# Transformer layers with mixture-of-experts over 256 tokens of width 1024

A Trainium2 kernel in Tile, and a series of changes to it. Each change is traced through the code, then its result is given.

The kernel keeps 256 tokens of width 1024 in SBUF and streams most of the weights from DRAM with `nc.sync` into slots of `ring` (3), `ring2` (4) and `ring3` (1). `split` has ScalarE and VectorE cut fp32 values into a high and a low `F32R` part, and TensorE multiplies these into eight PSUM banks under the tags "b" and "g". `Fill` interleaves generator steps, such as the attention chain `chain_s`, with the weight pairs of the large products. Each expert takes up to `CAP` = 64 gathered tokens, and the `For_i` loop between experts 19 and 20 runs experts again for tokens beyond that. The scheduler derives all semaphores from the reads and writes in the order in which the code emits them.

## The inputs

The reference program's inputs, by name, type and shape:

~~~text
x: float32 [1, 256, 1024]
ln_in_g: float32 [1024]
ln_in_b: float32 [1024]
w_in: float32 [1, 1024, 5120]
b_gate: float32 [1, 2048]
lambda_q1: float32 [1, 64]
lambda_k1: float32 [1, 64]
lambda_q2: float32 [1, 64]
lambda_k2: float32 [1, 64]
subln_w: float32 [1, 128]
rel_bias: float32 [1, 8, 257]
w_branch_a: float32 [1, 512, 1024]
w_branch_b: float32 [1, 512, 1024]
w_out: float32 [1, 1024, 1024]
ln1_g: float32 [1, 1024]
ln1_b: float32 [1, 1024]
w_router: float32 [1, 1024, 32]
b_router: float32 [1, 32]
w_exp_in: float32 [1, 32, 1024, 2048]
b_exp_in: float32 [1, 32, 2048]
w_exp_out: float32 [1, 32, 1024, 1024]
b_exp_out: float32 [1, 32, 1024]
ln2_g: float32 [1, 1024]
ln2_b: float32 [1, 1024]
c_2: float32 [1, 1024]
ada_w_2: float32 [2, 1024, 6144]
ada_b_2: float32 [2, 6144]
norm_mix_2: float32 [2, 1024]
norm_mlp_2: float32 [2, 1024]
w_in_ab_2: float32 [1, 1024, 3584]
conv_w_2: float32 [1, 3, 512]
hg_norm_2: float32 [1, 512]
lb_logits_2: float32 [3, 512]
w_out_ab_2: float32 [1, 1024, 1024]
w_qkv_2: float32 [1, 1024, 3072]
q_norm_2: float32 [1, 64]
k_norm_2: float32 [1, 64]
w_out_c_2: float32 [1, 1024, 1024]
mlp_w1_2: float32 [2, 1024, 4096]
mlp_w2_2: float32 [2, 4096, 1024]
~~~

## The kernel

This version passes the check below. Parts that the changes do not touch are left out, as marked.

~~~python
import math
from contextlib import ExitStack, contextmanager
import concourse.bass as bass
import concourse.tile as tile
from concourse import mybir
from concourse.bass import ds
from concourse._compat import with_exitstack
F32 = mybir.dt.float32
F32R = mybir.dt.float32r
I32 = mybir.dt.int32
U32 = mybir.dt.uint32
AF = mybir.ActivationFunctionType
ALU = mybir.AluOpType
AX = mybir.AxisListType
ET = mybir.EngineType
D = 1024
NE = 32
CAP = 64
ALPHA = 2.0 ** 0.25
LAM_INIT = 0.8 - 0.6 * math.exp(0.0)
NEG = -1.0e30
class Fill:
    def __init__(self):
        self.q = []
        self.rate = 1.0
        self.due = 0.0
    def add(self, g):
        self.q.append(g)
    def tick(self):
        self.due += self.rate
        while self.due >= 1.0:
            self.due -= 1.0
            self.one()
    def one(self):
        while self.q:
            try:
                next(self.q[0])
                return True
            except StopIteration:
                self.q.pop(0)
        return False
    def drain(self):
        while self.one():
            pass
        self.due = 0.0
class Spare:
    def __init__(self, first, second):
        self.first, self.second = first, second
# ... lines 49 to 61 left out
):
    nc = tc.nc
    V, S, G, T = nc.vector, nc.scalar, nc.gpsimd, nc.tensor
    PSUM = bass.MemoryType.PSUM
    const = ctx.enter_context(tc.tile_pool(name="const", bufs=1))
    act = ctx.enter_context(tc.tile_pool(name="act", bufs=1))
    ring = ctx.enter_context(tc.tile_pool(name="ring", bufs=3))
    wsp = ctx.enter_context(tc.tile_pool(name="wsp", bufs=2))
    t2 = ctx.enter_context(tc.tile_pool(name="t2", bufs=8))
    accp = ctx.enter_context(tc.tile_pool(name="accp", bufs=5))
    sm = ctx.enter_context(tc.tile_pool(name="sm", bufs=10))
    pp = ctx.enter_context(tc.tile_pool(name="pp", bufs=4, space=PSUM))
    dram = ctx.enter_context(tc.tile_pool(name="dram", bufs=1, space=bass.MemoryType.DRAM))
    def bank(name="bank", tag="b"):
        return pp.tile([128, 512], F32, tag=tag, name=name)
    def tmp(name, n=512, dt=F32):
        return t2.tile([128, 512], dt, tag="t", name=name)[:, :n]
    def small(name, n=32):
        return sm.tile([128, 64], F32, tag="m", name=name)[:, :n]
    def dump(name, ap):
        if dbg is not None and name in dbg:
            nc.sync.dma_start(dbg[name], ap)
    def bc_rows(src, n):
        return bass.AP(tensor=src.tensor, offset=src.offset, ap=[[0, 128], [1, n]])
    def rows_of(src, n, w=128):
        return bass.AP(tensor=src.tensor, offset=src.offset, ap=[[w, n], [1, w]])
    mark = {}
    keep = tc.keep_in_program_order
    fill = Fill()
    p1 = None
    x_tm = act.tile([128, 2, 1024], F32, name="x_tm")
    h1 = act.tile([128, 2, 1024], F32, name="h1")
    bcs = act.tile([128, 2, 1024], F32, name="bcs")
# ... lines 95 to 98 left out
    ident = const.tile([128, 128], F32, name="ident")
# ... lines 100 to 102 left out
    def wload(src, shape_str, pool=None, parts=1, pin=False, **kw):
        s = (pool or ring).tile([128, 4096], F32, tag="w", name="w")
        n = 1
        for d in src.shape[1:]:
            n *= d
        view = s[:, 0:n].rearrange(shape_str, **kw)
        k = src.shape[1] // parts
        for i in range(parts):
            ins = nc.sync.dma_start(view[:, i * k:(i + 1) * k], src[:, i * k:(i + 1) * k])
            mark["SP"] = ins.ins
            if pin:
                tc.keep_in_program_order(ins)
        return view
    def wcols(w, c0, ncol, k0=0, kc=8, pool=None, parts=1, pin=False):
        return wload(w[k0 * 128:(k0 + kc) * 128, c0:c0 + ncol].rearrange("(k p) n -> p k n", p=128),
                     "p (k n) -> p k n", k=kc, pool=pool, parts=parts, pin=pin)
# ... lines 119 to 123 left out
    raw1, raw2, rb = [accp.tile([128, 512], F32, tag="a", name=n) for n in ("raw1", "raw2", "rb")]
# ... lines 125 to 139 left out
    zero = const.tile([128, 1], F32, name="zero")
    V.memset(zero, 0.0)
    mhalf = const.tile([128, 1], F32, name="mhalf")
    V.memset(mhalf, -0.5)
    def rsqrt(dst, src, eps, scale=1.0):
        n = dst.shape[1]
        v, y, u = small("rsq_v", n), small("rsq_y", n), small("rsq_u", n)
        V.tensor_scalar(v, src, scale, eps, op0=ALU.mult, op1=ALU.add)
        V.tensor_scalar(u.bitcast(I32), v.bitcast(I32), 1, None, op0=ALU.arith_shift_right)
        V.tensor_scalar(y.bitcast(I32), u.bitcast(I32), -1.0, 1597463007.0, op0=ALU.mult, op1=ALU.add)
        for i in range(3):
            V.tensor_tensor(u, y, y, op=ALU.mult)
            V.scalar_tensor_tensor(u, v, -0.5, u, op0=ALU.mult, op1=ALU.mult)
            V.scalar_tensor_tensor(dst if i == 2 else y, u, 1.5, y, op0=ALU.add, op1=ALU.mult)
    def rsqrt_g(dst, src, eps, scale=1.0):
        n = dst.shape[1]
        v = small("rsq_v", n)
        V.tensor_scalar(v, src, scale, eps, op0=ALU.mult, op1=ALU.add)
        mark["G"] = G.tensor_tensor(dst, v, mhalf.to_broadcast([128, n]), op=ALU.pow).ins
    def stats(src, t, mv, name):
        st = small(name + "st", 12).rearrange("p (a k) -> p a k", a=2)
        for a in range(2):
            V.bn_stats(st[:, a, :], src[:, a * 512:(a + 1) * 512])
        return V.bn_aggr(mv[:, t, :], st).ins
    def split(hi, lo, src):
        mark["S"] = S.copy(hi, src).ins
        mark["V"] = V.tensor_tensor(lo, src, hi.bitcast(F32), op=ALU.subtract).ins
        return mark["V"]
    def two(a, c):
        return a[:, c:c + 2, :].rearrange("p a t -> p (a t)")
# ... lines 170 to 179 left out
    def evac_affine(xh, xl, g, b, keep=None):
        def f(c, p):
            v = tmp("aff") if keep is None else two(keep, c)
            S.activation(v[:, 0:256], p[:, 0:256], AF.Identity, bias=b[:, c:c + 1], scale=g[:, c:c + 1])
            V.tensor_scalar(v[:, 256:512], p[:, 256:512], g[:, c + 1:c + 2], b[:, c + 1:c + 2],
                            op0=ALU.mult, op1=ALU.add)
            if xh is not None:
                return split(two(xh, c), two(xl, c), v)
        return f
    hold, ready, deferred = [], [], []
    def wsplit(ws, k, n0):
        if ready:
            return ready.pop(0)
        wh = wsp.tile([128, 2, 512], F32R, tag="wh", name="wh")
        wl = wsp.tile([128, 2, 512], F32R, tag="wl", name="wl")
        with ExitStack() as held:
            for ins in hold.pop(0) if hold else ():
                held.enter_context(tc.issue_after(ins))
            split(wh, wl, ws[:, k:k + 2, n0:n0 + 512])
        return wh, wl
    def gemm_a(xh, xl, wk, outs, first=True, last=True):
        n = len(wk)
        for i in range(0, n, 2):
            ws, k, n0, _ = wk[i]
            wh, wl = wsplit(ws, k, n0)
            if i == 2:
                while deferred:
                    deferred.pop(0)()
            for j in range(2):
                a = first and i + j == 0
                z = last and i + j == n - 1
                c = wk[i + j][3]
                for t in range(2):
# ... lines 213 to 216 left out
                    T.matmul(outs[t], ls, wh[:, j, :], start=False, stop=z)
            fill.tick()
    def gemm_b(xh, xl, ws, n0, outs):
        for k in range(0, 8, 2):
            wh, wl = wsplit(ws, k, n0)
            for j in range(2):
                z = k + j == 7
                for m in range(4):
# ... lines 225 to 230 left out
                    last = T.matmul(o, ls, xh[:, k + j, :], start=False, stop=z and m % 2 == 1, skip_group_check=True)
            fill.tick()
        return last.ins
    def whole(ws, n0=0, ks=range(8)):
        return [(ws, k, n0, k) for k in ks]
    def gemm_wide(ah, al, tiles, outs, side=iter(()), done=lambda n, t: None, cut=False):
        for i, (ws, c) in enumerate(tiles):
            if i == len(tiles) - 1:
                gemm_tail(ah, al, ws, c, outs, first=i == 0, done=done, cut=cut)
                return
            for n in range(2):
                gemm_a(ah, al, [(ws, k, 512 * n, c + k) for k in range(4)], outs[n], first=i == 0, last=False)
            next(side, None)
            fill.drain()
    def pieces(n, t, split=True):
        return [slice(0, 256), slice(256, 512)] if split and n == 1 and t == 1 else [slice(0, 512)]
    def gemm_tail(ah, al, ws, c, outs, first=False, done=lambda n, t: None, cut=True):
        for n in range(2):
# ... lines 249 to 254 left out
            for t in range(2):
# ... lines 256 to 263 left out
                if n:
                    done(1, t)
            fill.tick()
    def banks(name):
        return [bank(name, "g") for _ in range(2)]
    st1 = ExitStack()
    st2 = ExitStack()
    ring2 = st2.enter_context(tc.tile_pool(name="ring2", bufs=4, reuse_waits="tile"))
    ring3 = st2.enter_context(tc.tile_pool(name="ring3", bufs=1, reuse_waits="tile"))
    p1 = st1.enter_context(tc.tile_pool(name="p1", bufs=1))
    bias_b0 = p1.tile([128, 5, 256], F32, name="bias")
    xhl = ring2.tile([128, 2, 8, 256], F32R, tag="w", name="xhl")
    ohl = ring2.tile([128, 2, 2, 4, 256], F32R, tag="w", name="ohl")
    qk = ring2.tile([128, 4096], F32, tag="w", name="qk")
    vab = ring2.tile([128, 4096], F32, tag="w", name="vab")
    wa_t1 = ring3.tile([128, 2, 4, 512], F32, tag="w", name="wa")
# ... lines 280 to 282 left out
    def bias_b(h):
        return bias_b0[:, h] if h < 5 else bias_b1[:, h - 5]
# ... lines 285 to 296 left out
    vT0 = const.tile([128, 16], F32, name="vT0")
# ... lines 298 to 303 left out
    def spread(*srcs, eng=nc.sync):
        for i, v in enumerate(srcs):
            n = 2048 // len(srcs)
            eng.dma_start(bflat[:, i * n:(i + 1) * n], bc_rows(v, n))
    slot_i = const.tile([128, 64], F32, name="slot_i")
# ... lines 309 to 319 left out
    def v_block(ws, dst):
        o = banks("vp")
        gemm_a(xh, xl, whole(ws), o)
        for t in range(2):
            S.copy(dst[:, t], o[t])
# ... lines 325 to 327 left out
    with tc.issue_after(first_end):
        vT = const.tile([128, 128], F32, name="vT")
# ... lines 330 to 332 left out
        abT = const.tile([128, 96], F32, name="abT")
# ... lines 334 to 337 left out
    with tc.issue_after(after_v):
# ... lines 339 to 341 left out
        extd = dram.tile([8, 384], F32, name="extd")
# ... lines 343 to 347 left out
    with tc.issue_after(after_v), tc.issue_after(after_s):
        u_lt = const.tile([128, 128], F32, name="u_lt")
        V.tensor_scalar(u_lt, jp[:, 0:128], 0.0, None, op0=ALU.is_gt)
        ones = const.tile([128, 128], F32, name="ones")
# ... lines 352 to 356 left out
    with tc.issue_after(after_v), tc.issue_after(first_move):
        lam = const.tile([128, 1], F32, name="lam")
# ... lines 359 to 364 left out
        sub8 = const.tile([128, 1], F32, name="sub8")
# ... lines 366 to 385 left out
    def chain_a():
# ... lines 387 to 402 left out
        def second(u):
            t, h = u
            s = held.pop(u)
            p = bank("aT")
            for kt in range(t + 1):
# ... lines 408 to 411 left out
        def third(u):
            t, h = u
            s, aT = held.pop(u)
            o = bank("oa")
            for kt in range(t + 1):
                T.matmul(o[:, 0:128], aT[:, kt * 128:(kt + 1) * 128], vA[:, kt, h * 128:(h + 1) * 128],
                         start=kt == 0, stop=kt == t)
            V.tensor_copy(oA[:, t, h * 128:(h + 1) * 128], o[:, 0:128])
            S.activation(s[:, 1, 0:128], o[:, 0:128], AF.Square, accum_out=ss[t][:, h:h + 1])
        def fin(t):
# ... lines 422 to 430 left out
            split(ohl[:, 0, 0, :, t * 128:(t + 1) * 128], ohl[:, 0, 1, :, t * 128:(t + 1) * 128],
                  v.rearrange("p (h q) -> p h q", h=4))
        for i in range(len(units) + 2):
            if i < len(units):
                first(units[i])
                yield
            if 0 < i <= len(units):
                second(units[i - 1])
            if i > 1:
# ... lines 440 to 446 left out
    def chain_b():
# ... lines 448 to 457 left out
        def second(j, t):
            s = held.pop((j, t))
            nk = 128 * (t + 1)
            if t == 0:
# ... lines 462 to 470 left out
        def third(j, t):
            if t:
                o = bank("ob")
                for c in range(2):
                    h = 2 * j + c
                    T.matmul(o[64 * c:64 * c + 64, 0:256], vB[:, 0, h * 64:(h + 1) * 64], pT[j][c][:, 0, :],
                             start=True, stop=False)
                    T.matmul(o[64 * c:64 * c + 64, 128:256], vB[:, 1, h * 64:(h + 1) * 64], pT[j][c][:, 1, 128:256],
                             start=False, stop=True)
                split(ohl[:, 1, 0, j, :], ohl[:, 1, 1, j, :], o[:, 0:256])
        units = [(j, t) for j in range(4) for t in range(2)]
        for i in range(len(units) + 2):
            if i < len(units):
                first(*units[i])
                yield
            if 0 < i <= len(units):
                second(*units[i - 1])
            if i > 1:
                third(*units[i - 2])
            yield
    silu_c = const.tile([128, 8], F32, name="silu_c")
    modT = [const.tile([128, 48], F32, name=f"modT{l}") for l in range(2)]
    scl = [const.tile([128, 2, 8], F32, name=f"scl{l}") for l in range(2)]
    def ada_pool(pool, kp=4):
        return [lambda i: pool.tile([128, kp, 512], F32, tag="wa", name="wa"), True, kp]
    ada_ring = [lambda i: wa_t1[:, i], True, 4]
    pending = []
    def ada(items, late=True):
# ... lines 499 to 511 left out
        def flush(h):
            if h[1] // 2 in (2, 5):
                pending.append(h)
            else:
                finish(*h)
        def load(l, j, i, pin=False):
# ... lines 518 to 523 left out
            return w
        held, got = [], None
        for n, (l, j, tag) in enumerate(items):
            if len(held) > 2:
                flush(held.pop(0))
            if late and n == len(items) - 1:
                while held:
                    flush(held.pop(0))
                yield
            if got is None:
                got = [load(l, j, i, True) for i in range(2)]
                yield
            kp = ada_ring[2]
            acc = accp.tile([128, 512], F32, tag="a", name="adacc")
            nxt = []
            for i in range(8 // kp):
                g_ = got[i]
                G.tensor_tensor(g_, g_, silu_c[:, kp * i:kp * i + kp, None].to_broadcast([128, kp, 512]), op=ALU.mult)
                if kp == 4:
# ... lines 543 to 548 left out
                if i + 2 < 8 // kp:
                    got.append(load(l, j, i + 2))
                elif ada_ring[1] and n + 1 < len(items):
                    nxt.append(load(*items[n + 1][0:2], i + 2 - 8 // kp))
            got = nxt or None
            held.append((l, j, acc, tag))
            yield
# ... lines 556 to 558 left out
    def finish_rows(last=False):
        if last:
            late_rows.extend(gate_row(*h) for h in drain(iter(())))
        while late_rows:
            late_rows.pop(0)()
    def gate_cols(j):
        return gate[:, j // 6, 512 * (j % 2):512 * (j % 2) + 512]
    def gate_row(l, j, acc, tag):
        p = bank("ada", tag)
        g = gate_cols(j)
        keep(T.matmul(p, ones, acc, start=True, stop=True))
        return lambda: V.tensor_tensor(g, g, p, op=ALU.add)
    def drain_into(side):
        for _ in side:
            pass
    def drain(side):
        drain_into(side)
        taken = list(pending)
        pending.clear()
        return taken
# ... lines 579 to 583 left out
    V.tensor_tensor(silu_c, silu_c, vT[:, 64:72], op=ALU.mult)
    fill.add(chain_a())
    fill.rate = 2.0
    ada0 = ada([(0, j, "g" if j > 3 else "b") for j in range(6)], late=False)
    next(ada0)
# ... lines 589 to 601 left out
    next(ada0, None)
    fill.add(chain_b())
    rr = const.tile([128, 2, 32], F32, name="rr")
    gw = const.tile([128, 2, 32], F32, name="gw")
    cnt = const.tile([128, 32], F32, name="cnt")
    wr = const.tile([128, 8, 32], F32, name="wr")
    brt = const.tile([128, 32], F32, name="brt")
# ... lines 609 to 616 left out
    for i in range(2):
        for n in range(2):
# ... lines 619 to 624 left out
            if i == 0:
                next(ada0)
    fill.drain()
    for i in range(2):
        for t in range(2):
# ... lines 630 to 646 left out
    def evac_plain(c, p):
        split(two(xh, c), two(xl, c), p)
    fm(lambda t, c: mg[:, t, c * 128:(c + 1) * 128], evac_plain, "mT")
    wo = [wcols(w_out[0], 0, 1024, k0=4 * i, kc=4, pool=ring, pin=True) for i in range(2)]
    spread(ln1_g, ln1_b)
    o = [banks("wo") for _ in range(2)]
    def join(n, t):
        V.scalar_tensor_tensor(x_tm[:, t, 512 * n:512 * (n + 1)], x_tm[:, t, 512 * n:512 * (n + 1)], ALPHA, o[n][t],
                               op0=ALU.mult, op1=ALU.add)
# ... lines 656 to 658 left out
    i8 = const.tile([128, 2, 8], U32, name="i8")
    f8 = small("f8", 16).rearrange("p (t k) -> p t k", t=2)
    Mr = const.tile([128, 2, 32], F32R, name="M")
    M = Mr.bitcast(F32)
# ... lines 663 to 666 left out
    bi = accp.tile([128, 512], F32, tag="a", name="bi")
    keep(nc.sync.dma_start(bi, b_exp_in[0].rearrange("e (q n) -> (e q) n", q=4)))
    first_acc = [(bank("pg", "g"), bank("pu", "g")) for _ in range(2)]
    def expert_bias(p, oh, q, pin=lambda i: i, halves=(0, 1)):
        for hv in halves:
            pin(T.matmul(p[64 * hv:64 * hv + 64, :], oh[:, q + hv:q + hv + 1].to_broadcast([128, 64]), bi,
                         start=True, stop=False))
    def first_bias(e, i, halves=(0, 1)):
        expert_bias(first_acc[e][i], ident[:, 4 * e:4 * e + 4], 2 * i, keep, halves)
# ... lines 676 to 707 left out
                                   op0=ALU.is_equal, op1=ALU.add)
    with tc.issue_after(mark["G"]):
        G.tensor_tensor(h1[:, 1], x_tm[:, 1], bcs[:, 0], op=ALU.mult)
        for t in (1, 0):
            G.tensor_tensor(h1[:, t], h1[:, t], bcs[:, 1], op=ALU.add)
    dump("h1", h1)
    dump("lg", lg)
    first_bias(0, 1)
    first_bias(1, 0)
    pr = bank("rank")
    keep(T.matmul(pr[:, 0:64], ur, Mr.rearrange("p t e -> p (t e)"), start=True, stop=False, skip_group_check=True))
    keep(T.matmul(pr[:, 32:64], onr, Mr[:, 0], start=False, stop=False, skip_group_check=True))
    keep(T.matmul(pr[:, 64:96], onr, Mr[:, 0], start=False, stop=False, skip_group_check=True))
    keep(T.matmul(pr[:, 64:96], onr, Mr[:, 1], start=False, stop=True, skip_group_check=True))
    V.scalar_tensor_tensor(rr, pr[:, 0:64].rearrange("p (t e) -> p t e", t=2), 1.0, M, op0=ALU.add, op1=ALU.mult)
    V.tensor_scalar(rr, rr, -1.0, None, op0=ALU.add)
    first_bias(1, 1)
    V.tensor_copy(cnt, pr[:, 64:96])
    st1.close()
    bo = []
    def load_bo():
        for n in range(2):
            bo.append(accp.tile([128, 512], F32, tag="a", name="bo")[0:32])
            nc.gpsimd.dma_start(bo[n], b_exp_out[0, :, 512 * n:512 * (n + 1)])
    n_tile = [0]
    def w_exp(e, only2=False):
        wi = w_exp_in[0, e] if isinstance(e, int) else w_exp_in[0, ds(e, 1)].rearrange("o k n -> (o k) n")
        wo_ = w_exp_out[0, e] if isinstance(e, int) else w_exp_out[0, ds(e, 1)].rearrange("o k n -> (o k) n")
        def pick():
            if only2:
                return ring2
            m = n_tile[0]
            n_tile[0] += 1
            return (ring2, ring, ring2, ring2, ring, ring3, ring, ring2)[m % 8] if m < 119 else (
                ring, ring, ring, ring2, ring2, ring3, ring2, ring2)[(m + 1) % 8]
        def tin(i):
            return wload(wi[i * 256:(i + 1) * 256, :].rearrange("(p r) n -> p r n", r=2), "p (r n) -> p r n", r=2,
                         pool=pick(), pin=not only2 and n_tile[0] <= 8,
                         parts=2 if isinstance(e, int) and e == n_exp - 1 and i > 1 else 1)
        def tout(i):
            return wload(wo_[i * 512:(i + 1) * 512, :].rearrange("(p r) n -> p r n", r=4), "p (r n) -> p r n", r=4,
                         pool=pick(), pin=not only2 and n_tile[0] <= 8,
                         parts=4 if isinstance(e, int) and e == n_exp - 1 and i == 1 else 1)
        def spare():
            src = wi[512:768, :].rearrange("(p r) n -> p r n", r=2)
            a = x_tm.rearrange("p t n -> p (t n)")
            b = [wsp.tile([128, 1024], F32, tag="wl", name="ws") for _ in range(2)]
            keep(nc.sync.dma_start(a, src[:, 0]))
            for q in range(2):
                keep(nc.sync.dma_start(b[q], src[:, 1, 1024 * q:1024 * (q + 1)]))
            return Spare(a, b)
        if isinstance(e, int) and e == 1:
            return [lambda: tin(0), lambda: tin(1), spare, lambda: tin(3)] + [lambda i=i: tout(i) for i in range(2)]
        return [lambda i=i: tin(i) for i in range(4)] + [lambda i=i: tout(i) for i in range(2)]
    def w_all(ld):
        w = [f() for f in ld]
        return w[0:4], w[4:6]
    def gather(rank_aps, pin=lambda i: i):
        n = len(rank_aps)
        xg = wsp.tile([128, 8, 128], F32, tag="wh", name="xg")
        sel = tmp("sel", 256).rearrange("p (t s) -> p t s", t=2)
        for t in range(2):
            for a in range(n):
                mark["sel"] = V.tensor_scalar(sel[:, t, a * 64:(a + 1) * 64], slot_i, rank_aps[a][:, t:t + 1], None,
                                              op0=ALU.is_equal).ins
        w = 64 * n
        for hf in range(2):
            p = bank("xg")
# ... lines 776 to 863 left out
    def facc_init():
        next(ada0, None)
        with tc.issue_after(first_sel):
            for t in range(2):
                V.tensor_scalar(facc[:, t], h1[:, t], ALPHA, None, op0=ALU.mult)
    def ln2_rows():
        for i, v in enumerate((ln2_g, ln2_b)):
            for n in range(2):
                row = tmp("row")[0:1]
                nc.gpsimd.dma_start(row, rows_of(v[512 * n:512 * (n + 1)], 1, 512) if len(v.shape) == 1 else rows_of(v[0:1, 512 * n:512 * (n + 1)], 1, 512))
                p = bank("row")
                T.matmul(p, ones[0:1, :], row, start=True, stop=True)
                S.copy(x_tm[:, i, 512 * n:512 * (n + 1)], p)
# ... lines 877 to 888 left out
    tab = const.tile([128, 2, 16], F32, name="tab")
    ti = const.tile([128, 20], I32, name="ti")
    row_f = const.tile([128, 1], F32, name="row_f")
    lbl = const.tile([128, 2, 4], F32, name="lbl")
    late = ctx.enter_context(tc.tile_pool(name="late", bufs=1, side="right"))
    u_gt = late.tile([128, 128], F32R, name="u_gt")
    zmask = late.tile([128, 128], F32R, name="zmask")
    st_m = ExitStack()
    masks = st_m.enter_context(tc.tile_pool(name="mask", bufs=1, side="right")).tile([128, 5, 128], I32, name="masks")
    def later_consts():
        G.iota(row_f, pattern=[[1, 1]], base=0, channel_multiplier=1, allow_small_or_imprecise_dtypes=True)
        nb = small("nb", 32)
        V.tensor_scalar(nb, cnt, float(CAP), None, op0=ALU.is_gt)
        for m in (2, 3):
            V.scalar_tensor_tensor(nb, cnt, float(m * CAP), nb, op0=ALU.is_gt, op1=ALU.add)
        cum = small("cum", 32)
        V.tensor_tensor_scan(cum, ones[:, 0:32], nb, 0.0, op0=ALU.mult, op1=ALU.add)
        pre = small("pre", 32)
        V.tensor_tensor(pre, cum, nb, op=ALU.subtract)
        ia = tmp("ia").rearrange("p (j e) -> p j e", j=16)
        ib = tmp("ib").rearrange("p (j e) -> p j e", j=16)
        jb = slot_i[:, 0:16, None].to_broadcast([128, 16, 32])
        V.tensor_tensor(ia, jb, pre[:, None, :].to_broadcast([128, 16, 32]), op=ALU.is_ge)
        V.tensor_tensor(ib, jb, cum[:, None, :].to_broadcast([128, 16, 32]), op=ALU.is_lt)
        V.tensor_tensor(ia, ia, ib, op=ALU.mult)
        V.tensor_tensor(ib, ia, slot_i[:, None, 0:32].to_broadcast([128, 16, 32]), op=ALU.mult)
        V.tensor_reduce(tab[:, 0], ib, axis=AX.X, op=ALU.add)
        V.tensor_tensor(ib, ia, pre[:, None, :].to_broadcast([128, 16, 32]), op=ALU.mult)
        V.tensor_reduce(tab[:, 1], ib, axis=AX.X, op=ALU.add)
        V.tensor_tensor(tab[:, 1], slot_i[:, 0:16], tab[:, 1], op=ALU.subtract)
        V.tensor_scalar(tab[:, 1], tab[:, 1], 1.0, float(CAP), op0=ALU.add, op1=ALU.mult)
        V.tensor_copy(ti[:, 0:16], tab[:, 0])
        V.tensor_copy(ti[:, 16:17], cum[:, 31:32])
        jp2 = tmp("jp2", 128, I32)
        G.iota(jp2, pattern=[[1, 128]], base=0, channel_multiplier=-1)
        V.tensor_scalar(u_gt, jp2, 0.0, None, op0=ALU.is_lt)
        V.tensor_scalar(zmask, jp2, 0.0, NEG, op0=ALU.is_le, op1=ALU.mult)
        col = tmp("col", 128, I32)
        G.iota(col, pattern=[[1, 128]], base=0, channel_multiplier=0)
        row_i = small("row_i", 1).bitcast(I32)
        G.iota(row_i, pattern=[[1, 1]], base=0, channel_multiplier=1)
        for i, sh in enumerate((4, 3, 2, 1, 0)):
            ci, ri = tmp("ci", 128, I32), small("ri", 1).bitcast(I32)
            V.tensor_scalar(ci, col, sh, None, op0=ALU.arith_shift_right)
            V.tensor_scalar(ri, row_i, sh, None, op0=ALU.arith_shift_right)
            rf = small("rf", 1)
            V.tensor_copy(rf, ri)
            V.tensor_scalar(masks[:, i, :], ci, rf, None, op0=ALU.is_equal)
        for i in range(4):
            V.tensor_tensor(masks[:, i, :], masks[:, i, :], masks[:, i + 1, :], op=ALU.subtract)
            V.tensor_tensor(masks[:, i, :], masks[:, i, :], u_lt, op=ALU.mult)
        lb = small("lb", 12).rearrange("p (a c) -> p a c", a=3)
        lmx = small("lmx", 4)
        lt = vT[:, 88:100].rearrange("p (a c) -> p a c", a=3)
        V.tensor_tensor(lmx, lt[:, 0], lt[:, 1], op=ALU.max)
        V.tensor_tensor(lmx, lmx, lt[:, 2], op=ALU.max)
        V.tensor_tensor(lb, lt, lmx[:, None, :].to_broadcast([128, 3, 4]), op=ALU.subtract)
        S.activation(lb, lb, AF.Exp)
        lsum = small("lsum", 4)
        V.tensor_tensor(lsum, lb[:, 0], lb[:, 1], op=ALU.add)
        V.tensor_tensor(lsum, lsum, lb[:, 2], op=ALU.add)
        V.reciprocal(lsum, lsum)
        V.tensor_tensor(lbl[:, 0], lb[:, 0], lsum, op=ALU.mult)
        V.tensor_scalar(lbl[:, 1], lbl[:, 0], -1.0, 1.0, op0=ALU.mult, op1=ALU.add)
    sums, xg1 = {}, []
    def after_first():
        with tc.issue_after(mark["up"]):
            xg1.append(gather([rr[:, :, 1]]))
        facc_init()
    def pairs_of(e0, e1, xg, got=None):
        for e in range(e0, e1, 2):
            nxt = None
            for a in range(2):
                ee = e + a
                ld = w_exp(ee)
                if got is not None:
                    w = got + [f() for f in ld[3:]]
                    got = None
                    tin, tout = w[0:4], w[4:6]
                else:
                    tin, tout = w_all(ld)
                if ee == 1:
                    xg = xg1.pop()
                expert(xg, a if e else 0, rr[:, :, ee], gw[:, :, ee], ident[:, 4 * ee:4 * ee + 4], tin, tout,
                       {0: after_first, 2: load_bo, 4: ln2_rows, 6: out_bias}.get(ee), first_acc[ee] if ee < 2 else None,
                       sums if ee == n_exp - 1 else None)
                if a == 0 and e + 2 < n_exp:
                    with tc.issue_after(mark["up"]):
                        nxt = gather([rr[:, :, e + 2 + b] for b in range(2)])
            xg = nxt
            if e == 0:
                later_consts()
        return xg
    xg = pairs_of(0, 20, xg)
    got = [f() for f in w_exp(20)[0:3]]
    with tc.issue_after(mark["SP"]):
        n_over = nc.values_load(ti[0:1, 16:17], min_val=0, max_val=15)
    with tc.For_i(0, n_over, 1) as it:
        eo = nc.values_load(ti[0:1, ds(it, 1)], engines=(ET.SP,), min_val=0, max_val=NE - 1)
        cur = small("cur", 2)
        V.tensor_copy(cur, tab[:, :, ds(it, 1)].rearrange("p a o -> p (a o)"))
        oh = small("oh", 32)
        V.tensor_scalar(oh, slot_i[:, 0:32], cur[:, 0:1], None, op0=ALU.is_equal)
        e4, ohc = small("e4", 4), small("ohc", 4)
        V.tensor_scalar(e4[:, 0:1], cur[:, 0:1], 4.0, None, op0=ALU.mult)
        V.tensor_scalar(e4, slot_i[:, 0:4], e4[:, 0:1], None, op0=ALU.add)
        V.tensor_scalar(ohc, e4, row_f, None, op0=ALU.is_equal)
        sel2 = small("sel2", 64).rearrange("p (t e) -> p t e", t=2)
        rk, gk = small("rk", 2), small("gk", 2)
        for src, dst in ((rr, rk), (gw, gk)):
            V.tensor_tensor(sel2, src, oh[:, None, :].to_broadcast([128, 2, 32]), op=ALU.mult)
            V.tensor_reduce(dst, sel2, axis=AX.X, op=ALU.add)
        V.tensor_scalar(rk, rk, cur[:, 1:2], None, op0=ALU.subtract)
        xo = gather([rk])
        tin, tout = w_all(w_exp(eo, only2=True))
        expert(xo, 0, rk, gk, ohc, tin, tout)
    pairs_of(20, n_exp, xg, got)
    w_ahead = [wcols(w_in_ab_2[0], 2048, 512), wcols(w_in_ab_2[0], 1536, 512), wcols(w_in_ab_2[0], 2560, 512)]
    dump("facc", facc)
    st2.close()
    xr = facc
    st3 = ExitStack()
    p3 = st3.enter_context(tc.tile_pool(name="p3", bufs=1, reuse_waits="tile"))
    xhl = p3.tile([128, 2, 8, 256], F32R, name="xhl3")
    xh, xl = xhl[:, 0], xhl[:, 1]
    def norm_fm(l, i, ws, side, tag="b", rtag="g", order=((0, 0), (0, 1), (1, 0), (1, 1)),
                early=False):
        ss = small("nss", 6).rearrange("p (t n) -> p t n", t=2)
# ... lines 1017 to 1019 left out
        sp = [[wsp.tile([128, 2, 512], F32R, tag=w, name=w) for w in ("wh", "wl")] for _ in range(2)]
# ... lines 1021 to 1023 left out
        if early:
            for q in range(2):
                keep(S.copy(sp[q][0], ws[:, 2 * q:2 * q + 2, 0:512]))
            rows.append(gate_row(*gates.pop(0)))
        for n, t in order:
            if (n, t) == order[2] and not early:
# ... lines 1030 to 1061 left out
        def col(a, c):
            return a[:, c:c + 1]
# ... lines 1064 to 1081 left out
    def mlp(l, last, w_first, items, then=lambda side: None):
        with tc.tile_pool(name="pm", bufs=2, reuse_waits="tile") as pm, tc.tile_pool(name="ram", bufs=2, reuse_waits="tile") as ram:
            ada_ring[:] = ada_pool(ram)
            acc = [[bank("acc") for _ in range(2)] for _ in range(2)]
            def up(f):
# ... lines 1087 to 1091 left out
                hh = pm.tile([128, 2, 4, 256], F32R, tag="hh", name="hh")
# ... lines 1093 to 1114 left out
    p4 = st.enter_context(tc.tile_pool(name="p4", bufs=1, reuse_waits="tile"))
    hq, hk, hb, hE, hM = [p4.tile([128, 4, 256], F32, name=f"fq{i}") for i in range(5)]
    yhl = p4.tile([128, 2, 8, 256], F32R, name="yhl")
    yh, yl = yhl[:, 0], yhl[:, 1]
    vv, sg_ = h1[:, 0].rearrange("p (t n) -> p t n", t=2), h1[:, 1].rearrange("p (t n) -> p t n", t=2)
    AT = p4.tile([128, 2, 4, 128], F32, name="AT")
    A01 = p4.tile([128, 4, 128], F32, name="A01")
    uu = p4.tile([128, 4, 258], F32, name="uu")
    cvs = [p4.tile([128, 512], F32, name=f"cv{m}") for m in range(2)]
    mv = small("ln2mv", 4).rearrange("p (t k) -> p t k", t=2)
    rs = small("ln2r", 2)
    def centre(t):
        for n in range(2):
            cols = slice(512 * n, 512 * (n + 1))
            V.scalar_tensor_tensor(xr[:, t, cols], sums[t, n], mv[:, t, 0:1], x_tm[:, 0, cols], op0=ALU.subtract,
                                   op1=ALU.mult)
# ... lines 1131 to 1144 left out
    ada_ring[:] = ada_pool(st.enter_context(tc.tile_pool(name="ra4", bufs=2, reuse_waits="tile")))
# ... lines 1146 to 1167 left out
    def flat(a):
        return a.rearrange("p h t -> p (h t)")
# ... lines 1170 to 1175 left out
    def upper(a, sz):
        return a.rearrange("p (n s) -> p n s", s=sz)[:, :, sz // 2:]
# ... lines 1178 to 1254 left out
    def hg_cols(c0, name, w=None, wide=False):
# ... lines 1256 to 1261 left out
        return o
    fill.rate = 1.0
    fill.add(chain_h())
    fill.add(chain_out())
    o = hg_cols(2560, "hi", w_ahead[2], wide=True)
    for t in range(2):
# ... lines 1268 to 1292 left out
    o = hg_cols(0, "ab")
    fill.drain()
    for m in range(2):
        V.tensor_tensor(cvs[m], cvs[m], o[m], op=ALU.mult)
# ... lines 1297 to 1305 left out
    def second_norm(side):
        dump("x_l0", xr)
        w = [wcols(w_qkv_2[0], 1024 * i, 512) for i in range(2)]
        norm_fm(1, 0, w[0], side, "g", "b")
        return w
# ... lines 1311 to 1315 left out
    p5 = st.enter_context(tc.tile_pool(name="p5", bufs=1, reuse_waits="tile"))
    vv = h1
    qk5 = p5.tile([128, 2, 2, 512], F32, name="qk5")
    qkT5 = p5.tile([128, 2, 8, 256], F32, name="qkT5")
    ohl5 = p5.tile([128, 2, 8, 256], F32R, name="ohl5")
    io = st_m.enter_context(tc.tile_pool(name="io", bufs=1, side="right")).tile([128, 2, 128], F32R, name="io")
    ident_r, ones_r = io[:, 0], io[:, 1]
    V.tensor_copy(ident_r, ident)
    V.tensor_copy(ones_r, ones)
    zp = st.enter_context(tc.tile_pool(name="zp", bufs=2, reuse_waits="tile"))
    ada_ring[:] = ada_pool(st.enter_context(tc.tile_pool(name="ra5", bufs=2)), 2)
    ada1 = ada([(1, j, "g" if j > 9 else "b") for j in (7, 8, 9, 10, 11)])
    next(ada1, None)
    def qk_half(i, hf):
        wq = wcols(w_qkv_2[0], 1024 * i + 512 * hf, 512) if hf else w_first[i]
        o = banks("qk5")
        gemm_a(xh, xl, whole(wq), o)
        finish_rows(i == 0 and hf == 1)
        def evac():
            for t in range(2):
                S.copy(qk5[:, i, t], o[t])
                sq = tmp("sq")
                S.activation(sq, o[t], AF.Square)
                V.tensor_reduce(ss5[hf][:, i, t], sq.rearrange("p (h d) -> p h d", h=8), axis=AX.X, op=ALU.add)
        deferred.append(evac)
    def v_half(hf):
        wv = wcols(w_qkv_2[0], 2048 + 512 * hf, 512)
        o = banks("v5")
        gemm_a(xh, xl, whole(wv), o)
        for t in range(2):
            S.copy(vv[:, t, 512 * hf:512 * (hf + 1)], o[t])
    ss5 = [small("ss5", 32).rearrange("p (i t h) -> p i t h", i=2, t=2) for _ in range(2)]
    def chain_s(hf):
        yield
        while deferred:
            deferred.pop(0)()
        r5 = small("r5", 32)
        rsqrt(r5, ss5[hf].rearrange("p i t h -> p (i t h)"), 1e-6, 1.0 / 64.0)
        r5 = r5.rearrange("p (i t h) -> p i t h", i=2, t=2)
        for i in range(2):
            for t in range(2):
                q3 = qk5[:, i, t].rearrange("p (h d) -> p h d", h=8)
                V.tensor_tensor(q3, q3, r5[:, i, t, :, None].to_broadcast([128, 8, 64]), op=ALU.mult)
        yield
        for i in range(2):
            def ev(c, p, i=i):
                V.tensor_scalar(two(qkT5[:, i], 4 * hf + c), p, vT[:, 101 + i:102 + i],
                                0.125 if i == 0 else 1.0, op0=ALU.mult, op1=ALU.mult)
            fm(lambda t, c, i=i: qk5[:, i, t, c * 128:(c + 1) * 128], ev, "qkT5", n=4)
            yield
        held = {}
        def first(c):
            Z = zp.tile([128, 2, 384], F32, tag="Z", name="Z")
            E = zp.tile([128, 2, 384], F32, tag="E", name="E")
            L = zp.tile([128, 2, 384], F32, tag="L", name="L")
            pzs = []
            for a in range(2):
                pz = bank("pz")
                q_ = qkT5[64 * a:64 * a + 64, 0, c]
                k_ = qkT5[64 * a:64 * a + 64, 1, c]
                T.matmul(pz[:, 0:256], k_[:, 0:128], q_, start=True, stop=False, skip_group_check=True)
                T.matmul(pz[:, 256:384], k_[:, 128:256], q_[:, 128:256], start=False, stop=False,
                         skip_group_check=True)
                T.matmul(pz.rearrange("p (a k) -> p a k", a=2)[:, :, 0:128], ident_r,
                         zmask[:, None, :].to_broadcast([128, 2, 128]), start=False, stop=True, skip_group_check=True)
                S.activation(E[:, a], pz[:, 0:384], AF.Abs)
                pzs.append(pz)
            S.activation(E, E, AF.Exp, scale=-1.0)
            S.activation(E, E, AF.Ln, bias=1.0)
# ... lines 1385 to 1387 left out
            Lh, Ll = [zp.tile([128, 2, 384], F32R, tag=n[0], name=n) for n in ("Eh", "Ll")]
            split(Lh, Ll, L)
            held[c] = Z, (Lh, Ll)
        def second(c):
            Z, Ls = held[c]
            p0, p1 = [bank("pl").rearrange("p (a k) -> p a k", a=2) for _ in range(2)]
            p1 = p1[:, :, 0:128]
            for i, l in enumerate(Ls):
                T.matmul(p0, u_gt, l[:, :, 0:256], start=i == 0, stop=False, skip_group_check=True)
                T.matmul(p0[:, :, 128:256], ones_r, l[:, :, 256:384], start=False, stop=i == 1, skip_group_check=True)
                T.matmul(p1, u_gt, l[:, :, 256:384], start=i == 0, stop=i == 1, skip_group_check=True)
            V.tensor_tensor(Z[:, :, 0:256], Z[:, :, 0:256], p0, op=ALU.subtract)
            V.tensor_tensor(Z[:, :, 256:384], Z[:, :, 256:384], p1, op=ALU.subtract)
            S.activation(Z, Z, AF.Exp)
        def third(c):
            Z, _ = held.pop(c)
            po = bank("po5")
            for a in range(2):
                h = 2 * c + a
                T.matmul(po[64 * a:64 * a + 64, 0:256], vv[:, 0, h * 64:(h + 1) * 64], Z[:, a, 0:256],
                         start=True, stop=False)
                T.matmul(po[64 * a:64 * a + 64, 128:256], vv[:, 1, h * 64:(h + 1) * 64], Z[:, a, 256:384],
                         start=False, stop=True)
            split(ohl5[:, 0, c], ohl5[:, 1, c], po[:, 0:256])
        for i in range(6):
            if i < 4:
                first(4 * hf + i)
                yield
            if 0 <= i - 1 < 4:
                second(4 * hf + i - 1)
                yield
            if 0 <= i - 2 < 4:
                third(4 * hf + i - 2)
                yield
    fill.rate = 1.42
    qk_half(0, 0)
    next(ada1, None)
    qk_half(1, 0)
    next(ada1, None)
    tc.keep_in_program_order(S.preload_act_table_set("natural_log_exp_and_others"))
    fill.add(chain_s(0))
    v_half(0)
    next(ada1, None)
    qk_half(0, 1)
    next(ada1, None)
    qk_half(1, 1)
    fill.add(chain_s(1))
    v_half(1)
    fill.drain()
    w_first = proj_out(1, ohl5[:, 0], ohl5[:, 1], w_out_c_2[0], (0, 1), ada1)
    st.close()
    st_m.close()
    mlp(1, True, w_first, [])
    st3.close()
_INS = ['x', 'ln_in_g', 'ln_in_b', 'w_in', 'b_gate', 'lambda_q1', 'lambda_k1', 'lambda_q2', 'lambda_k2',
        'subln_w', 'rel_bias', 'w_branch_a', 'w_branch_b', 'w_out', 'ln1_g', 'ln1_b', 'w_router', 'b_router',
        'w_exp_in', 'b_exp_in', 'w_exp_out', 'b_exp_out', 'ln2_g', 'ln2_b', 'c_2', 'ada_w_2', 'ada_b_2',
        'norm_mix_2', 'norm_mlp_2', 'w_in_ab_2', 'conv_w_2', 'hg_norm_2', 'lb_logits_2', 'w_out_ab_2',
        'w_qkv_2', 'q_norm_2', 'k_norm_2', 'w_out_c_2', 'mlp_w1_2', 'mlp_w2_2']
_OUTS = [((1, 256, 1024), 'float32')]
def kernel(**inputs):
    import numpy as _np
    import concourse.bacc as _bacc
    import concourse.tile as _tile
    from concourse import mybir as _mybir
    from concourse.bass_utils import run_bass_kernel_spmd as _run
    nc = _bacc.Bacc("TRN2", target_bir_lowering=False, num_devices=1)
    arrays, args = {}, []
    for name in _INS:
        a = _np.ascontiguousarray(inputs[name])
        arrays[f"in_{name}_dram"] = a
        args.append(nc.dram_tensor(f"in_{name}_dram", a.shape, _mybir.dt.from_np(a.dtype), kind="ExternalInput").ap())
    for i, (shape, dtype) in enumerate(_OUTS):
        dt = _mybir.dt.from_np(_np.dtype(dtype))
        args.append(nc.dram_tensor(f"out_{i}_dram", shape, dt, kind="ExternalOutput").ap())
# ... lines 1463 to 1467 left out
~~~

## The check

Each version is built for the chip and then run in the instruction-level simulator with its race detector on. The run must end, and the outputs must be finite and agree with the reference within bounds. A version can fail by a data race (a PSUM bank conflict among them), a semaphore race, a deadlock, NaN or inf, wrong values, a read of memory that it has not written, or a refusal by the build. The simulator fills memory that was never written with NaN and refuses most reads of bytes that still belong to an earlier tile. Tile gives a tile its slot at its first write; tiles of one tag take their slots in the order in which the code first writes them, while other ready work may be reordered; a deadlock over slots is found when the kernel is built.

## Change 1, to the kernel above

~~~diff
--- before.py
+++ after.py
@@ -1347,8 +1347,6 @@
     ss5 = [small("ss5", 32).rearrange("p (i t h) -> p i t h", i=2, t=2) for _ in range(2)]
     def chain_s(hf):
         yield
-        while deferred:
-            deferred.pop(0)()
         r5 = small("r5", 32)
         rsqrt(r5, ss5[hf].rearrange("p i t h -> p (i t h)"), 1e-6, 1.0 / 64.0)
         r5 = r5.rearrange("p (i t h) -> p i t h", i=2, t=2)
~~~

The edit deletes from `chain_s` the loop that runs whatever is left in `deferred`, so the `evac` closures of `qk_half` are run only by the other code that empties that list. Two things are to be checked: whether both `evac` closures of a half run before `chain_s` reads `ss5[hf]`, and whether they write `qk5` before `chain_s` scales and transposes it.

`gemm_a` runs `i` over 0, 2, 4, 6, empties `deferred` at `i == 2`, and ends each pass with `fill.tick()`. The `evac` of `qk_half(0, hf)` therefore runs inside `qk_half(1, hf)`, and that of `qk_half(1, hf)` inside `v_half(hf)`, between its first and second tick. `fill.drain()` sets `due` to 0.0 and ticks at rate 1.0 leave it there. Eight ticks at 1.42 add 11.36, so 0.36 stands at `fill.add(chain_s(0))`.

The first tick of `v_half(0)` reaches 1.78 and takes one step, the bare `yield`. The second reaches 2.20, after both closures, and only then does `rsqrt` read `ss5[0]`. For half 1, twenty ticks add 28.40, so the first tick reaches 1.82: again one step.

Each `evac` also copies both `t` of `qk5[:, i, t]`. Scaling is in the step of `rsqrt`, and the transposes are the third and fourth steps. `v_half(0)` grants six steps, so half 0 is transposed before `qk_half(1, 1)` emits the `evac` that overwrites `qk5[:, 0]`. The deleted loop had nothing left to run.

Verdict: it passes the check.

Result: the version passed the check.

## Change 2, to the kernel above

~~~diff
--- before.py
+++ after.py
@@ -738,8 +738,9 @@
                 return ring2
             m = n_tile[0]
             n_tile[0] += 1
-            return (ring2, ring, ring2, ring2, ring, ring3, ring, ring2)[m % 8] if m < 119 else (
-                ring, ring, ring, ring2, ring2, ring3, ring2, ring2)[(m + 1) % 8]
+            return {"1": ring, "2": ring2, "3": ring3}[
+                "21221312" [m % 8] if m < 88 else "21321212"[m % 8] if m < 96 else
+                "21321221"[m % 8] if m < 104 else "11322221"[m % 8]]
         def tin(i):
             return wload(wi[i * 256:(i + 1) * 256, :].rearrange("(p r) n -> p r n", r=2), "p (r n) -> p r n", r=2,
                          pool=pick(), pin=not only2 and n_tile[0] <= 8,
@@ -962,7 +963,7 @@
                 ee = e + a
                 ld = w_exp(ee)
                 if got is not None:
-                    w = got + [f() for f in ld[3:]]
+                    w = got + [f() for f in ld[len(got):]]
                     got = None
                     tin, tout = w[0:4], w[4:6]
                 else:
@@ -980,7 +981,7 @@
                 later_consts()
         return xg
     xg = pairs_of(0, 20, xg)
-    got = [f() for f in w_exp(20)[0:3]]
+    got = [f() for f in w_exp(20)[0:5]]
     with tc.issue_after(mark["SP"]):
         n_over = nc.values_load(ti[0:1, 16:17], min_val=0, max_val=15)
     with tc.For_i(0, n_over, 1) as it:
~~~

The edit gives `pick` a new pool table from tile 88 on and loads five of expert 20's tiles, not three, before `For_i`. Two things are to be checked: whether the `ring2` slots not held by `got` suffice for the six `only2` tiles of a loop pass, and whether `got` plus `ld[len(got):]` gives `expert` its four `tin` and two `tout` tiles in order.

Expert 1 loads one tile through `spare`, so experts 0 to 19 count 6 · 20 − 1 = 119 tiles. Expert 20 starts at `m` = 119, and its first five tiles index "11322221" at 7, 0, 1, 2, 3: `ring`, `ring`, `ring`, `ring3`, `ring2`. `got[4]`, which is `tout(0)`, holds one of the four `ring2` slots, and three remain. The loop body loads six tiles of tag "w" from `ring2`, so it uses all four slots, and the block starts as a unit only when these are free.

Only expert 20 reads `got[4]`, in `pairs_of(20, n_exp, xg, got)` after the loop. Its products need PSUM accumulators, made by the same `expert`, without preset ones, as in the loop body. Tiles of one tag are first written in code order, so expert 20's accumulators come behind the loop's.

The second place holds: `ld[5:]` is `tout(1)`, so `w[0:4]` and `w[4:6]` are in order. The circle remains: the loop waits for a fourth `ring2` slot, that slot waits for expert 20, and expert 20 waits for the loop.

Verdict: it deadlocks.

Result: the version deadlocked.

~~~text
DeadlockException: Deadlock detected!
Tile w_4860 (needed by I-4797, BassTileLoopBlock from kernel.py::987) is waiting for a slot of tag 'w' (without tag= or offset=, a tile's tag is its name) of pool 'ring2' (bufs=4); only 1 of that tag's slots is held (by w_4781), but this control-flow block can't start until as many are free as its body uses.
Tile w_5092 (needed by I-5093, InstDMACopy from kernel.py::111) is waiting for a slot of tag 'w' (without tag= or offset=, a tile's tag is its name) of pool 'ring' (bufs=3); all of that tag's slots are held by w_4773, w_4775, w_4777.
Tile w_5098 (needed by I-5099, InstDMACopy from kernel.py::111) is waiting for a slot of tag 'w' (without tag= or offset=, a tile's tag is its name) of pool 'ring3' (bufs=1); all of that tag's slots are held by w_4779.
[cut]
~~~

## Change 3, to the kernel above

~~~diff
--- before.py
+++ after.py
@@ -1419,7 +1419,7 @@
             if 0 <= i - 2 < 4:
                 third(4 * hf + i - 2)
                 yield
-    fill.rate = 1.42
+    fill.rate = 1.35
     qk_half(0, 0)
     next(ada1, None)
     qk_half(1, 0)
~~~

The edit lowers `fill.rate` from 1.42 to 1.35 for the last attention block, which moves the steps of `chain_s` to other ticks of `gemm_a`. Two things are to be checked: whether each `third` is still emitted after `v_half` has written the columns of `vv` it reads, and whether both `evac` closures of a half still run before `rsqrt` reads `ss5[hf]`.

`chain_s` reaches its first `third` on its tenth step: the bare `yield`, `rsqrt` with scaling, two `fm` steps, then `first`, `first`, `second`, `first`, `second`, `third`. `fill.add(chain_s(hf))` stands before `v_half(hf)`, whose `gemm_a` ticks four times. These ticks add 5.40 to a `due` below 1.0, so they grant at most six steps. Every `third` is thus emitted after the `S.copy` into `vv`. Its heads 8·hf to 8·hf + 7 are the 512 columns which that copy writes, and the tracked read-after-write orders the matmul behind it.

The `evac` of `qk_half(0, hf)` runs at `i == 2` in `qk_half(1, hf)`. With `due` at 0.0 when the rate is set, eight ticks leave 0.80, so the first tick of `v_half(0)` reaches 2.15 and takes two steps before `i == 2`. The second step begins with `while deferred:`, which runs the remaining `evac` just before `rsqrt`. In half 1 whichever of the two loops comes first runs it. Four ticks grant at least five steps, so half 0 is transposed before `qk_half(1, 1)` overwrites `qk5`.

Verdict: it passes the check.

Result: the version passed the check.

## Change 4, to the kernel above

~~~diff
--- before.py
+++ after.py
@@ -738,8 +738,9 @@
                 return ring2
             m = n_tile[0]
             n_tile[0] += 1
-            return (ring2, ring, ring2, ring2, ring, ring3, ring, ring2)[m % 8] if m < 119 else (
-                ring, ring, ring, ring2, ring2, ring3, ring2, ring2)[(m + 1) % 8]
+            return {"1": ring, "2": ring2, "3": ring3}[
+                "21221312" [m % 8] if m < 88 else "21321212"[m % 8] if m < 96 else
+                "21321221"[m % 8] if m < 104 else "11322221"[m % 8]]
         def tin(i):
             return wload(wi[i * 256:(i + 1) * 256, :].rearrange("(p r) n -> p r n", r=2), "p (r n) -> p r n", r=2,
                          pool=pick(), pin=not only2 and n_tile[0] <= 8,
~~~

The edit replaces the table by which `pick` assigns expert weight tiles to `ring`, `ring2` and `ring3`, with new patterns from tile 88 on. Two things are to be checked: whether each tile's slot is freed by work that does not itself wait on that tile's load, and whether the three tiles in `got` leave `ring2` the slots that the `only2` loads inside `For_i` need.

Each of the four strings has three "1", four "2" and one "3", the `bufs` of `ring`, `ring2` and `ring3`, and the strings change at multiples of 8. Expert 1 counts five tiles, so expert `e` from 2 on starts at `m` = 6e − 1. Six tiles within one repeating string never exceed its counts. The experts that cross a change are 14 with 2, 1, 3, 1, 2, 2, expert 16 with 2, 2, 1, 3, 2, 1, and expert 17 with 2, 2, 1, 1, 1, 3. Each stays within 3, 4 and 1 slots.

No tile therefore needs the slot of another tile of its own expert. From tile 88 on it waits for a slot only on earlier experts and, after `For_i`, on the loop; their tiles come first in each tag's order and their work needs no later load.

`got` is `m` = 119, 120, 121, which index "11322221" at 7, 0, 1: all `ring`. The last four `ring2` tiles before the loop are 115 to 118, read by expert 19, which is emitted before `For_i`. All four `ring2` slots become free without the loop, and the six `only2` tiles rotate through them.

Verdict: it passes the check.

Result: the version passed the check.

## Change 5, to the kernel above

~~~diff
--- before.py
+++ after.py
@@ -962,7 +962,7 @@
                 ee = e + a
                 ld = w_exp(ee)
                 if got is not None:
-                    w = got + [f() for f in ld[3:]]
+                    w = got + [f() for f in ld[len(got):]]
                     got = None
                     tin, tout = w[0:4], w[4:6]
                 else:
@@ -980,7 +980,7 @@
                 later_consts()
         return xg
     xg = pairs_of(0, 20, xg)
-    got = [f() for f in w_exp(20)[0:3]]
+    got = [f() for f in w_exp(20)[0:5]]
     with tc.issue_after(mark["SP"]):
         n_over = nc.values_load(ti[0:1, 16:17], min_val=0, max_val=15)
     with tc.For_i(0, n_over, 1) as it:
~~~

The edit loads five of expert 20's six weight tiles before `For_i`, where three were loaded, and slices the remaining loads by `len(got)`. Two things are to be checked: whether `expert` 20 receives each `tin` and `tout` tile once and in order, and whether the `ring2` slots not held by `got` suffice for the six `only2` tiles of a loop pass.

`w_exp(20)[0:5]` calls `tin(0)` to `tin(3)` and `tout(0)`. In `pairs_of`, `ld[len(got):]` is `ld[5:]`, the single `tout(1)`. So `w[0:4]` is the four `tin` tiles and `w[4:6]` the two `tout` tiles, each loaded once. The first place holds.

Experts 0 to 19 count 6 · 20 − 1 = 119 tiles, because `spare` does not call `pick`. For `m` = 119 to 123 the index `(m + 1) % 8` is 0 to 4: `ring`, `ring`, `ring`, `ring2`, `ring2`. `got[3]` and `got[4]` hold two of the four `ring2` slots. The loop body loads six `ring2` tiles of tag "w", so it uses all four, and its block starts as a unit only when four are free. Two are.

Only expert 20, emitted after the loop, reads `got[3]` and `got[4]`. Its PSUM accumulators come from the same `expert` as the loop's, and tiles of one tag are first written in code order, so they follow the loop's. The loop waits for expert 20's slots and expert 20 waits for the loop.

Verdict: it deadlocks.

Result: the version deadlocked.

~~~text
DeadlockException: Deadlock detected!
Tile w_4860 (needed by I-4797, BassTileLoopBlock from kernel.py::986) is waiting for a slot of tag 'w' (without tag= or offset=, a tile's tag is its name) of pool 'ring2' (bufs=4); only 2 of that tag's slots are held (by w_4779, w_4781), but this control-flow block can't start until as many are free as its body uses.
Tile w_5092 (needed by I-5093, InstDMACopy from kernel.py::111) is waiting for a slot of tag 'w' (without tag= or offset=, a tile's tag is its name) of pool 'ring' (bufs=3); all of that tag's slots are held by w_4773, w_4775, w_4777.
Tile w_5196 (needed by I-5197, InstDMACopy from kernel.py::111) is waiting for a slot of tag 'w' (without tag= or offset=, a tile's tag is its name) of pool 'ring3' (bufs=1); all of that tag's slots are held by w_4966.
[cut]
~~~
